# A change to a kernel

A Trainium2 kernel in Tile. Each change is traced through the code before it is run; then its result is given, and at the end why.

## The inputs

From the reference program:

~~~python
D_MODEL = 2048
BATCH = 1
SEQ = 256
DEPTH = 2
GRID_W = 64
CTX_LEN = 256
HEAD_DIM = 128
GDN_HEADS = 8
NA_HEADS = 8
GDN_WIDTH = GDN_HEADS * HEAD_DIM
NA_WIDTH = NA_HEADS * HEAD_DIM
GDN_CONV = 5
GDN_CHUNK = 64
NA_KH = 8
NA_KW = 16
SC_CONV = 3
FFN_HIDDEN = -(-8 * D_MODEL // (3 * 256)) * 256
ROPE_THETA = 10000.0
NORM_EPS = 1e-6
EVEN_SEGS = (GDN_WIDTH, GDN_WIDTH, NA_WIDTH, NA_WIDTH, 2 * GDN_HEADS, 2 * GDN_HEADS, GDN_WIDTH, NA_WIDTH, GDN_WIDTH)
N_CTX_SEGS = 6
kernel_name = 'hybrid_gdn_natten_shortconv_dit'
_drawn_inputs = setup_inputs
def setup_inputs(seed: int = 0) -> dict:
    key = jax.random.key(seed)
    ks = iter(jax.random.split(key, 32))
    n_even, n_odd = (DEPTH + 1) // 2, DEPTH // 2
    f32 = jnp.float32
    d = D_MODEL
    def normal(shape, scale):
        return jax.random.normal(next(ks), shape, f32) * scale
    def gain(shape):
        return 1.0 + normal(shape, 0.02)
    dt = jnp.exp(jax.random.uniform(next(ks), (n_even, 2, GDN_HEADS), f32,
                                    minval=math.log(1e-3), maxval=math.log(1e-1)))
    a_log = jnp.log(jax.random.uniform(next(ks), (n_even, 2, GDN_HEADS), f32, minval=1.0, maxval=16.0))
    mix_w = GDN_WIDTH + NA_WIDTH
    return {
        'x': normal((BATCH, SEQ, d), 1.0),
        'c': normal((BATCH, d), 1.0),
        'ctx': normal((BATCH, CTX_LEN, d), 1.0),
        'c_ctx': normal((d,), 1.0),
        'ada_w': normal((DEPTH, d, 6 * d), 0.5 * d ** -0.5),
        'ada_b': normal((DEPTH, 6 * d), 0.02),
        'norm_mix': gain((DEPTH, d)),
        'norm_ffn': gain((DEPTH, d)),
        'ffn_w_gate': normal((DEPTH, d, FFN_HIDDEN), d ** -0.5),
        'ffn_w_up': normal((DEPTH, d, FFN_HIDDEN), d ** -0.5),
        'ffn_w_down': normal((DEPTH, FFN_HIDDEN, d), FFN_HIDDEN ** -0.5),
        'final_norm': gain((d,)),
        'ev_w_in': normal((n_even, d, sum(EVEN_SEGS)), d ** -0.5),
        'ev_conv': normal((n_even, GDN_CONV, 3 * GDN_WIDTH), GDN_CONV ** -0.5),
        'ev_a_log': a_log,
        'ev_dt_bias': dt + jnp.log(-jnp.expm1(-dt)),
        'ev_gdn_norm': gain((n_even, HEAD_DIM)),
        'ev_rpb': normal((n_even, NA_HEADS, 2 * NA_KH - 1, 2 * NA_KW - 1), 0.1),
        'ev_w_out': normal((n_even, mix_w, d), mix_w ** -0.5),
        'od_w_in': normal((n_odd, d, 3 * d), d ** -0.5),
        'od_conv': normal((n_odd, SC_CONV, d), SC_CONV ** -0.5),
        'od_w_out': normal((n_odd, d, d), d ** -0.5),
    }
def setup_inputs(seed=0):
    import zlib
    import numpy as np
    out = dict(_drawn_inputs(seed))
    spreads = {}
    factors = {'norm_mix': 4.565,
     'norm_ffn': 7.271,
     'final_norm': 2.784,
     'ev_gdn_norm': 8.0,
     'ev_rpb': 8.0}
    for name, (base, spread) in spreads.items():
        noise = np.random.default_rng([zlib.crc32(name.encode()), seed]).standard_normal(out[name].shape)
        drawn = base * np.exp(spread * noise) if base else spread * noise
        out[name] = jnp.asarray(drawn.astype(out[name].dtype))
    for name, factor in factors.items():
        out[name] = (out[name] * factor).astype(out[name].dtype)
    return out
~~~

## The kernel

This version passes the check below. Parts that the changes do not touch are left out, as marked.

~~~python
import math
from contextlib import ExitStack
import numpy as np
import concourse.bass as bass
import concourse.tile as tile
from concourse import mybir
import concourse._compat as _compat
def _warn_once_fixed(msg, *args, **kwargs):
    kwargs.pop("level", None)
_compat.warn_once_per_call_stack = _warn_once_fixed
_compat.log.warn_once_per_call_stack = _warn_once_fixed
try:
# ... lines 13 to 18 left out
OP = mybir.AluOpType
AX = mybir.AxisListType
D = 2048
KT = D // 128
# ... lines 23 to 25 left out
HD = 128
RAW = 4
G2 = 4
XDT = 2
CV = 4
# ... lines 31 to 42 stand in the diff
HEAD = 2
PO = 96
PS0 = 255
PS1 = 160
PS = (PS0, PS1)
RAW2 = 6
SP2 = 4
C_KA, C_VA, C_KB, C_VB, C_AB, C_QA, C_QB, C_ZA = 0, 1024, 2048, 3072, 4096, 4128, 5152, 6176
# ... lines 51 to 87 left out
def body(tc, x, c, ctx, c_ctx, ada_w, ada_b, norm_mix, norm_ffn, ffn_w_gate, ffn_w_up, ffn_w_down,
# ... lines 89 to 91 left out
    PE, ACT, DVE, POOL, SP = nc.tensor, nc.scalar, nc.vector, nc.gpsimd, nc.sync
    PSUM = bass.MemoryType.PSUM
    Stack = ExitStack
# ... lines 95 to 98 left out
        def tile(self, shape, dtype, **kw):
            n = int(np.prod(shape[1:]))
            m = -(-n // 16) * 16
            if m == n:
                return self.p.tile(shape, dtype, **kw)
            t = self.p.tile([shape[0], m], dtype, **kw)[:, 0:n]
            if len(shape) == 2:
                return t
            names = "abcd"[:len(shape) - 1]
            return t.rearrange(f"p ({' '.join(names)}) -> p {' '.join(names)}", **dict(zip(names, shape[1:])))
    def pool(name, bufs=1, stack=root, **kw):
        if kw.get("space") is not bass.MemoryType.DRAM:
            kw.setdefault("reuse_waits", "tile")
        p = stack.enter_context(tc.tile_pool(name=name, bufs=bufs, **kw))
        return p if "space" in kw else Rows(p)
# ... lines 114 to 118 left out
    mm = pool("mm", bufs=4, space=PSUM)
    sm = pool("sm", bufs=2, space=PSUM)
    dram = pool("scratch", space=bass.MemoryType.DRAM)
    def mmt():
        return mm.tile([128, 512], F32, name="mm", tag="mm")
    small = [sm]
    def smt():
        small.append(small.pop(0))
        return small[0].tile([128, 512], F32, name="sm", tag="sm")
# ... lines 128 to 136 left out
    def split(hi, lo, src, eng=None):
        ACT.activation(hi, src, AF.Copy)
        (eng or DVE).tensor_tensor(lo, src, hi, op=OP.subtract)
# ... lines 140 to 149 left out
    cT = cpool.tile([128, 32], F32, name="cT")
# ... lines 151 to 158 left out
    for l_, s_ in ((0, 3), (1, 0), (1, 3)):
        shc[l_, s_] = cpool.tile([128, KT], F32, name=f"sh{l_}{s_}")
        scc[l_, s_] = cpool.tile([128, KT], F32, name=f"sc{l_}{s_}")
    gcol[0, 2] = cpool.tile([128, KT], F32, name="g02")
    for l_, s_ in ((0, 2), (0, 5), (1, 2), (1, 5)):
        row_d[l_, s_] = dram.tile([16, 128], F32, name=f"row{l_}{s_}")
# ... lines 165 to 171 left out
        DVE.tensor_tensor(s, r, r, op=OP.mult)
        DVE.scalar_tensor_tensor(s, s, -0.5, v, op0=OP.mult, op1=OP.mult)
        DVE.scalar_tensor_tensor(r, s, 1.5, r, op0=OP.add, op1=OP.mult)
# ... lines 175 to 177 left out
        raw = wp["pool"].tile([128, nk, W], F32, name="raw", tag="raw", bufs=wp["raw"])
# ... lines 179 to 183 left out
    last_lo = [None]
    def split_w(raw, behind=None):
        hi = wp["pool"].tile([128, 1024], F32R, name="whi", tag="whi", bufs=wp["split"])
        lo = wp["pool"].tile([128, 1024], F32R, name="wlo", tag="wlo", bufs=wp["split"])
        with Stack() as order:
            for ins in behind or ():
                order.enter_context(tc.issue_after(ins.ins))
            acopy(hi, raw)
            last_lo[0] = DVE.tensor_tensor(lo, raw, hi, op=OP.subtract).ins
        return hi, lo
    def w_steps(segs, ks, behind=None):
        W = sum(s[2] for s in segs)
        nk = 1024 // W
        for g in range(0, len(ks), nk):
            assert ks[g + nk - 1] == ks[g] + nk - 1
# ... lines 199 to 204 stand in the diff
            keep.append(s)
            if i < head - 1:
                yield i, []
            elif i < n - TAIL:
                yield i, keep[:]
                keep.clear()
            elif i == n - 1:
                yield i, keep
            else:
                yield i, []
    def tm_stream(segs, ks, lhs, toks, evac, normed=None):
# ... lines 216 to 218 left out
        ps = [[None] * nb for _ in toks]
        for i, group in grouped(((k, (hi, lo) + lhs(k)) for k, hi, lo in w_steps(segs, ks, normed)), len(ks), head):
            last = i == len(ks) - 1
            if not last:
                for ti, t in enumerate(toks if group else ()):
                    for g, (hi, lo, lh, ll) in enumerate(group):
                        first = i < head and g == 0
                        a, b = lh(t), ll(t)
                        for n in range(nb):
                            if first:
                                ps[ti][n] = mmt()
# ... lines 230 to 236 stand in the diff
                        for hi, lo, lh, ll in group:
                            c_ = slice(n * 512, (n + 1) * 512)
                            PE.matmul(ps[ti][n], lh(t), hi[:, c_], start=False, stop=False)
                            PE.matmul(ps[ti][n], lh(t), lo[:, c_], start=False, stop=False)
# ... lines 241 to 252 stand in the diff
                        PE.matmul(ps[f][:, 0:len(ws) * 256], a, h0[:, 0:len(ws) * 256], start=True, stop=False)
# ... lines 254 to 261 stand in the diff
    def ada_done(l, seg, kind, gamma, fs_, p):
        if kind == "sc":
            DVE.scalar_tensor_tensor(scc[l, seg - 1][:, fs_], p, 1.0, gamma[:, fs_], op0=OP.add, op1=OP.mult)
        else:
            DVE.tensor_copy((shc if kind == "sh" else gcol)[l, seg][:, fs_], p)
    def ada_job(pool_, l, seg, kind, gamma=None):
        wr = ada_w[l].rearrange("(k p) n -> p k n", p=128)
        for blk in range(2):
            c0 = seg * D + blk * 1024
            acc = pool_.tile([128, 1024], F32, name="acc", tag="acc", bufs=1)
# ... lines 272 to 274 left out
                raw = pool_.tile([128, 1024], F32, name="araw", tag="araw", bufs=2)
# ... lines 276 to 295 left out
    def ada_mixer(pool_, parts):
        wr = ada_w[0].rearrange("(k p) n -> p k n", p=128)
        blocks = [(seg, kind, gamma, b) for seg, kind, gamma in parts for b in range(4)]
        accs, raws = {}, {}
        def load(i):
# ... lines 301 to 305 left out
            if not k:
                acc = accs[n] = pool_.tile([128, 512], F32, name="acc", tag="acc", bufs=2)
                POOL.memset(acc, 0.0)
                SP.dma_start(acc[0:1, :], ada_b[0:1, c0:c0 + 512])
            raws[i] = pool_.tile([128, 512], F32, name="araw", tag="araw", bufs=AB)
            SP.dma_start(raws[i], wr[:, k, c0:c0 + 512])
        def total(i):
            n, k = divmod(i, KT)
            with tc.issue_after(last_lo[0]):
                DVE.scalar_tensor_tensor(accs[n], raws.pop(i), cT[:, k:k + 1], accs[n], op0=OP.mult, op1=OP.add)
        def close(n):
            seg, kind, gamma, b = blocks[n]
            acc = accs.pop(n)
            p = smt()
            for f in range(4):
                PE.matmul(p[:, f:f + 1], acc[:, f * 128:(f + 1) * 128], ones[:, 0:1], start=True, stop=True)
            ada_done(0, seg, kind, gamma, slice(b * 4, b * 4 + 4), p[:, 0:4])
            if kind == "row" and b == 3:
                p = smt()
                transpose(p[0:16, 0:128], gcol[0, seg])
                g = pool_.tile([16, 128], F32, name="grow", tag="araw", bufs=AB)
                DVE.tensor_copy(g, p[0:16, 0:128])
                SP.dma_start(row_d[0, seg], g)
# ... lines 329 to 338 left out
    def load_row(l, seg):
        r = rpool.tile([128, D], F32, name="row", tag="row", bufs=1)
        src = row_d[l, seg]
        ACT.dma_start(r, bass.AP(tensor=src.tensor, offset=src.offset, ap=[[0, 128], [1, D]]))
        return r
    class Pump:
# ... lines 345 to 357 left out
        def finish(self):
            for _ in self.it:
                pass
            self.done = True
    later = []
    def defer(f, *args):
        later.append((f, args))
    def flush():
# ... lines 366 to 374 stand in the diff
                pump(n)
    hlstk, hcstk = Stack(), Stack()
    hlp = pool("h_lat", stack=hlstk)
    hcp = pool("h_ctx", stack=hcstk)
# ... lines 379 to 386 left out
    def gdt():
        return gdp.tile([128, 512], F32, name="gd", tag="gd")
# ... lines 389 to 416 left out
    wv = ev_w_in[0]
    ks = list(range(KT))
    def lhsh(k):
# ... lines 420 to 426 stand in the diff
                SP.dma_start(raw[:, :, s, :], adr[:, g:g + 4, s, b * 256:(b + 1) * 256])
            for j in range(4):
# ... lines 429 to 437 stand in the diff
                i = s * 2 + f
                PE.matmul(p[:, i * 2:i * 2 + 2], mrow[:, i * 128:(i + 1) * 128], C("sel"), start=True, stop=True)
        kk = slice(2 * b, 2 * b + 2)
        DVE.tensor_tensor(sh0[:, kk, :], p[:, 0:4].rearrange("p (k w) -> p k w", w=2),
                          bT[:, kk, None].to_broadcast([128, 2, 2]), op=OP.add)
# ... lines 443 to 448 stand in the diff
                transpose(p[:, t * 128:(t + 1) * 128], xn[:, t, k * 128:(k + 1) * 128])
            for w in range(2):
                m = sp.tile([128, 256], F32, name="modt", tag="modt", bufs=4)
# ... lines 452 to 457 stand in the diff
            SP.dma_start(xn[:, t, :], src[0, (t % 2) * 128:(t % 2 + 1) * 128, :])
        ss = sp.tile([128, 4], F32, name="ss")
        junk = sp.tile([128, D], F32, name="junk")
# ... lines 461 to 465 left out
        p = smt()
# ... lines 467 to 478 left out
    scale = HD ** -0.5
    kd = dram.tile([128, 4, 8, 128], F32, name="kd")
    vd_ = dram.tile([128, 4, 8, 128], F32, name="vd_")
    kTd = dram.tile([128, 2, 8, 256], F32, name="kTd")
    qTd = dram.tile([128, 8, 256], F32, name="qTd")
    zd = dram.tile([128, 2, 1024], F32, name="zd")
    cosT, sinT = C("cos"), C("sin")
    def hslice(d_, t0, n, q):
        return d_[:, t0:t0 + n, q * 4:q * 4 + 4, :].rearrange("p t h e -> p t (h e)")
    def conv_silu(x_, seqs, ft):
# ... lines 489 to 493 left out
        ACT.activation(o, x_, AF.Copy, scale=tap(2))
        for i in (0, 1, 3, 4):
            a, b = max(0, 2 - i), min(256, 258 - i)
            DVE.scalar_tensor_tensor(ov[:, :, a:b], xv[:, :, a + i - 2:b + i - 2], tap(i), ov[:, :, a:b],
                                     op0=OP.mult, op1=OP.add)
        ACT.activation(o, o, AF.Silu)
        return o
# ... lines 501 to 511 stand in the diff
                cvs[i] = conv_silu(st_[i], n // 2, c0 + q * 4 + i)
            def back(i):
                pt = smt()
                for t in range(n):
                    ins = transpose(pt[:, t * 128:(t + 1) * 128], cvs[i][:, t * 128:(t + 1) * 128])
                    if not t:
                        tc.keep_in_program_order(ins)
                acopy(out_t[:, 0:n, i, :], pt[:, 0:n * 128].rearrange("p (t e) -> p t e", t=n))
                if sums:
                    sq = kvp.tile([128, 128], F32, name="sq", tag="sq", bufs=1)
# ... lines 522 to 530 left out
    def normalise(xt, n, rs_):
        for t in range(n):
# ... lines 533 to 535 left out
            if t < 2:
# ... lines 537 to 545 left out
                DVE.tensor_tensor(x2, x2, r[:, 0], op=OP.add)
    def to_features(dst, src, pst):
        for g in range(2):
            pt = pst()
            for i in range(2):
                for t in range(2):
                    transpose(pt[:, i * 256 + t * 128:i * 256 + (t + 1) * 128], src[:, t, g * 2 + i, :])
            copy(dst[:, g * 2:g * 2 + 2, :], pt.rearrange("p (i e) -> p i e", i=2))
# ... lines 554 to 564 stand in the diff
            rq = rstd(kvp, ss[:, 0:2], [128, 2, 4], 8, 1.0, "rq")
            DVE.tensor_scalar(rq, rq, scale, None, op0=OP.mult)
            normalise(qt, 2, rq)
            for g in range(2):
                qf = kvp.tile([128, 2, 256], F32, name="qf", tag="cv", bufs=CV)
                pt = smt()
                for i in range(2):
# ... lines 572 to 586 stand in the diff
    adap = pool("ada", stack=rstk, side="right")
    gw = pool("gdn", stack=rstk, side="right")
    kvs = Stack()
    kvp = pool("kv", stack=kvs, side="right")
    ACT.dma_start(gnb, ev_gdn_norm[0:1, :].to_broadcast([128, 128]))
# ... lines 592 to 599 stand in the diff
    split(abw[:, :, 0:32], abw[:, :, 32:64], abr)
    pw = smt()
    for w in range(2):
        o = pw[:, w * 256:(w + 1) * 256]
        for k in ks:
            if k:
                PE.matmul(o[0:32], abw[:, k, 0:32], h_lo(w, k), start=False, stop=False)
            PE.matmul(o[0:64], abw[:, k, :], h_hi(w, k), start=k == 0, stop=k == KT - 1)
            if not k:
                PE.matmul(o[0:32], abw[:, k, 0:32], h_lo(w, k), start=False, stop=False)
    abs_ = gw.tile([64, 512], F32, name="abs", tag="m2", bufs=G2)
    acopy(abs_, pw[0:64, :])
    pab = smt()
    for t in range(4):
        PE.matmul(pab[:, t * 32:(t + 1) * 32], abs_[:, t * 128:(t + 1) * 128], C("fold")[0:64, :], start=True, stop=True)
    gsh = [128, 2, 4, 8]
    g_t = epool.tile(gsh, F32, name="g_t")
    beta = epool.tile(gsh, F32, name="beta")
    eg = epool.tile([128, 3, 2, 4, 8], F32, name="eg")
# ... lines 619 to 629 stand in the diff
        DVE.tensor_scalar(z, z, 80.0, None, op0=OP.min)
        ACT.activation(beta, z, AF.Exp)
        DVE.tensor_scalar(beta, beta, 1.0, None, op0=OP.add)
        DVE.reciprocal(beta, beta)
        DVE.tensor_scalar(z, av, -1.0, None, op0=OP.mult)
        DVE.tensor_tensor(z, z, av, op=OP.min)
        ACT.activation(u, z, AF.Exp)
        ACT.activation(ea, alog, AF.Exp)
        DVE.tensor_scalar(z, u, 2.0, None, op0=OP.add)
        DVE.reciprocal(z, z)
        DVE.tensor_tensor(z, z, u, op=OP.mult)
        DVE.tensor_tensor(t2, z, z, op=OP.mult)
# ... lines 642 to 644 left out
        DVE.scalar_tensor_tensor(u, u, 1.0, z, op0=OP.add, op1=OP.mult)
        DVE.tensor_scalar(u, u, 2.0, None, op0=OP.mult)
        DVE.scalar_tensor_tensor(u, av, 0.0, u, op0=OP.max, op1=OP.add)
        for d in range(2):
            DVE.scalar_tensor_tensor(g_t[:, d], u[:, d], -1.0, ea[:, None, d * 8:d * 8 + 8].to_broadcast([128, 4, 8]),
                                     op0=OP.mult, op1=OP.mult)
        pg = smt()
        for kind, ms in enumerate((("le", "ge"), ("gt", "lt"), ("ones", "ones"))):
            for d in range(2):
                PE.matmul(pg[:, kind * 64 + d * 32:kind * 64 + d * 32 + 32], C(ms[d]),
                          g_t[:, d].rearrange("p t h -> p (t h)"), start=True, stop=True)
        ACT.activation(eg.rearrange("p a d t h -> p (a d t h)"), pg[:, 0:192], AF.Exp)
# ... lines 657 to 662 stand in the diff
        return gw.tile([128, 1024], F32, name=name, tag=tag, bufs=bufs)
    def g2(name, bufs=G2):
        return gw.tile([128, 4, 128], F32, name=name, tag="m2", bufs=bufs)
    def decay(d, tt, q):
# ... lines 667 to 669 left out
        pD = gdt()
        for i in range(4):
            PE.matmul(pD[:, i * 128:(i + 1) * 128], gm[:, i, :], C(("le", "ge")[d]), start=True, stop=True)
# ... lines 673 to 679 left out
    def load_feat(tag, src, pool_=None, bufs=1):
# ... lines 681 to 683 left out
    def chunk_matrices(seq):
        t0 = 2 * seq
        n64 = gw.tile([128, 16, 64], F32, name="n64", tag="n64", bufs=1)
        n32 = gw.tile([128, 16, 32], F32, name="n32", tag="n32", bufs=1)
        dgs = g4("dgs", "diag").rearrange("p (n c) -> p n c", n=32)
        for q in range(2):
            ktok = load_tok("ktok", kd, t0, q)
            kT = g4("kT", "kT").rearrange("p (h t) -> p h t", h=4)
            to_features(kT, ktok, gdt)
            SP.dma_start(kTd[:, seq, q * 4:q * 4 + 4, :], kT)
            for ti in range(2):
# ... lines 695 to 706 left out
                for b in range(4):
                    s_ = slice(b * 32, b * 32 + 32)
                    DVE.transpose(dgs[s_, n0:n0 + 4, :], nt[s_, 0, :, s_])
                    acopy(dgs[s_, 16 + n0:20 + n0, :], nt[s_, 1, :, s_])
                for j in range(4):
                    d, i = j % 2, j ^ 1
                    POOL.tensor_copy(n32[j * 32:j * 32 + 32, n0:n0 + 4, :], nt[j * 32:j * 32 + 32, d, :, i * 32:i * 32 + 32])
                for j in range(2):
                    acopy(n64[j * 64:j * 64 + 64, n0:n0 + 4, :], nt[j * 64:j * 64 + 64, j, :, (1 - j) * 64:(2 - j) * 64])
# ... lines 716 to 729 stand in the diff
        sub_tmp = g2("sub_tmp").rearrange("p i e -> p (i e)")
        for j in range(31):
            n = 31 - j
            tmp = sub_tmp[:, 0:n * (j + 1)].rearrange("p (r c) -> p r c", r=n)
            DVE.tensor_tensor(tmp, lsol[:, j + 1:32, j:j + 1].to_broadcast([128, n, j + 1]),
                              zsol[:, j:j + 1, 0:j + 1].to_broadcast([128, n, j + 1]), op=OP.mult)
            DVE.tensor_tensor(zsol[:, j + 1:32, 0:j + 1], zsol[:, j + 1:32, 0:j + 1], tmp, op=OP.subtract)
        DVE.tensor_copy(lsol, zsol.rearrange("p r c -> p c r"))
        dz = dram.tile([2, 4, 2, 2, 8, 1024], F32, name="dz", tag="dz", bufs=2)
# ... lines 739 to 753 stand in the diff
        for b in range(4):
            s_ = slice(b * 32, b * 32 + 32)
# ... lines 756 to 761 stand in the diff
                return slice(b * w, (b + 1) * w)
            def xc(b):
                return slice((b * w) % 64, (b * w) % 64 + w)
# ... lines 765 to 774 stand in the diff
            for n in range(8):
                for d, jb, ib in pairs:
                    PE.matmul(pTv[blk(jb), n, :], Y[blk(ib), n, :], xdT[blk(ib), d * 8 + n, blk(ib)], start=True, stop=True)
            if w == 32:
                pZ = gdt()
                pZv = pZ[:, 0:8 * w].rearrange("p (n c) -> p n c", n=8)
                for n in range(8):
                    for d, jb, ib in pairs:
                        PE.matmul(pZv[blk(ib), n, :], xdT[blk(ib), d * 8 + n, blk(ib)], Y[blk(ib), n, :], start=True, stop=True)
                for d, jb, ib in pairs:
                    DVE.tensor_scalar(xd[blk(ib), d * 8:d * 8 + 8, xc(jb)], pZv[blk(ib)], -1.0, None, op0=OP.mult)
            for d, jb, ib in pairs:
                ACT.activation(xdT[blk(jb), d * 8:d * 8 + 8, blk(ib)], pTv[blk(jb)], AF.Copy, scale=-1.0)
        return xdT
    def scan(q, seq, xdT, AT=None, qT=None, kT=None, o_t=None):
        hs = [q * 4 + i for i in range(4)]
        if kT is None:
            kT = load_feat("kT", kTd[:, seq, q * 4:q * 4 + 4, :])
# ... lines 793 to 795 left out
        for step in range(2):
            for d in range(2):
# ... lines 798 to 826 left out
                if seq or step == 0:
                    vd = g2("vd")
                    for i in range(4):
                        ACT.activation(vd[:, i, :], pY[:, i * 128:(i + 1) * 128], AF.Copy,
                                       scale=brest[:, d, tt, hs[i]:hs[i] + 1])
# ... lines 832 to 836 left out
                    else:
                        for i in range(4):
                            DVE.scalar_tensor_tensor(sv[:, i, :], sv[:, i, :], eg[:, 2, d, tt, hs[i]:hs[i] + 1],
                                                     pS[:, i * 128:(i + 1) * 128], op0=OP.mult, op1=OP.add)
                if not seq:
                    vn = g2("vn")
                    for i in range(4):
                        ACT.activation(vn[:, i, :], pY[:, i * 128:(i + 1) * 128], AF.Copy,
                                       scale=beta[:, d, tt, hs[i]:hs[i] + 1])
                    pA = gdt()
                    for i in range(4):
                        PE.matmul(pA[:, i * 128:(i + 1) * 128], AT[:, d * 8 + ti * 4 + i, :], vn[:, i, :], start=True, stop=True)
                    ov = o_t[:, ti]
# ... lines 850 to 857 stand in the diff
        drive(fm_stream([(wv, C_VA + q * 512, 512)], ks, [0, 1], va_evac(q)))
# ... lines 859 to 866 stand in the diff
        qT = load_feat("qT", qTd[:, q * 4:q * 4 + 4, :], lg, 1)
        kT = load_feat("kT", kTd[:, 0, q * 4:q * 4 + 4, :])
        AT = lg.tile([128, 16, 128], F32, name="AT", tag="AT", bufs=2)
        for ti in range(2):
            tok = slice(ti * 128, ti * 128 + 128)
            pK = gdt()
            for i in range(4):
                PE.matmul(pK[:, i * 128:(i + 1) * 128], kT[:, i, tok], qT[:, i, tok], start=True, stop=True)
            for d in range(2):
                em = decay(d, ti, q)
                DVE.tensor_tensor(em, em, C(("le", "ge")[d])[:, None, :].to_broadcast([128, 4, 128]), op=OP.mult)
                DVE.tensor_tensor(AT[:, d * 8 + ti * 4:d * 8 + ti * 4 + 4, :],
                                  pK.rearrange("p (i e) -> p i e", i=4), em, op=OP.mult)
        return AT
    def latent_quad(q, xdT, AT):
        qT = load_feat("qT", qTd[:, q * 4:q * 4 + 4, :], lg, 1)
        kT = load_feat("kT", kTd[:, 0, q * 4:q * 4 + 4, :])
        o_t = lgo.tile([128, 2, 4, 128], F32, name="o_t", tag="o_t", bufs=2)
        scan(q, 0, xdT, AT, qT, kT, o_t)
        return o_t
    def latent_out(q, o_t):
# ... lines 888 to 893 left out
        ro = rstd(gw, sso, [128, 2, 4], 8, HD, "ro")
# ... lines 895 to 898 left out
        for g in range(2):
            pt = gdt()
            for i in range(2):
# ... lines 902 to 919 stand in the diff
    def stage(dst, n, by=None):
        def f(i, *p):
            st_ = nsp.tile([128, 512], F32, name="nst", tag="nst", bufs=NST)[:, 0:n]
            if by is None:
# ... lines 924 to 937 stand in the diff
    yp = pool("y_na", stack=lgs, side="right")
    for l_, n_ in ((yhi, "yhi3"), (ylo, "ylo3")):
        l_.append(yp.tile([128, 4, 256], F32R, name=n_))
    bandf = C("band")
    turn = [0]
    def nat(h):
        turn[0] ^= 1
        return gdt() if h >= GH and turn[0] else smt()
    def na_scores(h):
        kb = nap.tile([128, 512], F32, name="kb", tag="kb", bufs=2)
        qb = nap.tile([128, 256], F32, name="qb", tag="qb", bufs=2)
        bq = nap.tile([128, 6, 64], F32, name="bq", tag="bq", bufs=2)
        br = nap.tile([128, 6, 64], F32, name="br", tag="br", bufs=1)
# ... lines 951 to 957 stand in the diff
        out_ = []
        for t in range(2):
            p = nat(h)
            PE.matmul(p, qb[:, t * 128:(t + 1) * 128], kb, start=True, stop=False)
            PE.matmul(p[:, 0:256], C("flip"), bq[:, 2 - 2 * t:6 - 2 * t, :].rearrange("p s c -> p (s c)"),
# ... lines 963 to 972 left out
    def na_values(h, ss):
# ... lines 974 to 982 left out
        for j in range(4):
            PE.matmul(po[:, 0:256], vb[:, j, :], PT[:, j, :], start=j == 0, stop=j == 3)
        split(yhi[2 + h // 4][:, h % 4, :], ylo[2 + h // 4][:, h % 4, :], po[:, 0:256])
    def za_evac(ti, n, p):
        o = nsp.tile([128, 512], F32, name="zst", tag="nst", bufs=NST)
# ... lines 988 to 994 stand in the diff
        na_values(h, held)
        held = ahead
    drive(tm_stream([(wv, C_ZA, 1024)], ks, lhsh, [0, 1], za_evac), pump, R_ZA)
    for q in range(2):
        latent_out(q, o_ts[q])
    nastk.close()
    hlstk.close()
    wstk.close()
# ... lines 1003 to 1035 left out
                xt_ = pool_.tile([128, 512], F32, name="xc", tag="xc", bufs=4)
# ... lines 1037 to 1052 left out
    def split_on_the_fly(pool_, src):
        def f(k):
            hi = pool_.tile([128, 256], F32R, name="ahi", tag="ahi", bufs=3)
# ... lines 1056 to 1082 left out
    for half in range(2):
# ... lines 1084 to 1087 left out
    def ffn(l, jobs_fn, n_jobs):
        fs = Stack()
        hp = pool(f"ffn_h{l}", stack=fs)
        hi = hp.tile([128, KT, 256], F32R, name="fhi", tag="fhi", bufs=1)
# ... lines 1092 to 1095 left out
        pump = Pump(jobs, PS[l], n_jobs)
# ... lines 1097 to 1133 left out
        for half in range(2):
# ... lines 1135 to 1148 left out
    pump = Pump([ada_job(adp, 1, 2, "row"), ada_job(adp, 1, 4, "sc", gamma=g_ffn[1])], PO, 64)
# ... lines 1150 to 1154 left out
    for half in range(2):
# ... lines 1156 to 1186 left out
    for half in range(2):
# ... lines 1188 to 1205 left out
def kernel(**inputs):
# ... lines 1207 to 1210 left out
    def give(name, a):
        a = np.ascontiguousarray(a)
        arrays[f"in_{name}_dram"] = a
        args.append(nc.dram_tensor(f"in_{name}_dram", a.shape, mybir.dt.from_np(a.dtype), kind="ExternalInput").ap())
# ... lines 1215 to 1217 left out
    args.append(nc.dram_tensor("out_0_dram", (1, 256, D), F32, kind="ExternalOutput").ap())
# ... lines 1219 to 1222 left out
~~~

## The check

Each version is built for the chip and then run in the instruction-level simulator with its race detector on. The run must end, and the outputs must be finite and agree with the reference within bounds. A version can fail by a data race, a semaphore race, a deadlock, NaN or inf, wrong values, a read of memory that it has not written, or a refusal by the build. The simulator fills memory that was never written with NaN and refuses most reads of bytes that still belong to an earlier tile. Tile gives a tile its slot at its first write; tiles of one tag take their slots in the order in which the code first writes them, while other ready work may be reordered; a deadlock over slots is found when the kernel is built. The race detector takes semaphore waits and drains, with what follows from them, as order. Queue order serves between TensorE's matmuls and transposes, except in the row-tile case below; on another engine it does not order a compute instruction's write after an earlier compute instruction's read, whatever the distance. It also counts as data races, when nothing orders them, two engines on one PSUM bank and 32-partition quadrant, reads included; two matmuls from different row tiles of one tiling mode into one bank and quadrant; and two Pool instructions in which different Q7 cores both read or both write the same 16 partitions, the cores being counted from each operand's start partition. A wait on an engine's compute instruction covers its earlier compute instructions. Most reads of SBUF or PSUM bytes last written under another tensor's name are refused, padding included.

## Change 1, to the kernel above

~~~diff
--- before.py
+++ after.py
@@ -31,12 +31,13 @@
 GH = 6
 YO = (2, 0, 1, 3)
 NPT = 1
+P_INV = (30, 32, 79, 80)
 AB = 6
 AHEAD = 6
 LAG = 3
-R_QB = 1.0
+R_QB = 0.6
 R_KB = 1.8
-R_ZA = 1.8
+R_ZA = 1.5
 R_WO = 2.0
 NST = 2
 TAIL = 2
@@ -199,6 +200,7 @@
             hi, lo = split_w(load_w(segs, ks[g], nk), behind if g // nk in (2, 3) else None)
             for j in range(nk):
                 yield ks[g] + j, hi[:, j * W:(j + 1) * W], lo[:, j * W:(j + 1) * W]
+    last_mm = [None]
     def grouped(steps, n, head=1):
         keep = []
         for i, (k, s) in enumerate(steps):
@@ -230,7 +232,7 @@
                             PE.matmul(ps[ti][n], a, hi[:, n * 512:(n + 1) * 512], start=first, stop=False)
                             PE.matmul(ps[ti][n], a, lo[:, n * 512:(n + 1) * 512], start=False, stop=False)
                         for n in range(nb):
-                            PE.matmul(ps[ti][n], b, hi[:, n * 512:(n + 1) * 512], start=False, stop=False)
+                            last_mm[0] = PE.matmul(ps[ti][n], b, hi[:, n * 512:(n + 1) * 512], start=False, stop=False).ins
             else:
                 for ti, t in enumerate(toks):
                     for n in range(nb):
@@ -241,12 +243,13 @@
                             PE.matmul(ps[ti][n], ll(t), hi[:, c_], start=False, stop=hi is group[-1][0])
                         evac(ti, n, ps[ti][n])
             yield
-    def fm_stream(segs, ks, ws, evac):
-        ps = [None] * 4
+    def fm_stream(segs, ks, ws, evac, bank=None):
+        nf = sum(s[2] for s in segs) // 128
+        ps = [None] * nf
         for i, group in grouped(((k, (k, hi, lo)) for k, hi, lo in w_steps(segs, ks)), len(ks)):
-            for f in range(4):
+            for f in range(nf):
                 if i == 0:
-                    ps[f] = mmt()
+                    ps[f] = (bank or mmt)()
                 for g, (k, hi, lo) in enumerate(group):
                     a, b = hi[:, f * 128:(f + 1) * 128], lo[:, f * 128:(f + 1) * 128]
                     if i == 0:
@@ -254,8 +257,8 @@
                     for j, (wt, mv) in enumerate(((a, h_hi), (a, h_lo), (b, h_hi))):
                         for n, w in enumerate(ws):
                             if j or i:
-                                PE.matmul(ps[f][:, n * 256:(n + 1) * 256], wt, mv(w, k), start=False,
-                                          stop=i == len(ks) - 1 and g == len(group) - 1 and j == 2 and w == ws[-1])
+                                last_mm[0] = PE.matmul(ps[f][:, n * 256:(n + 1) * 256], wt, mv(w, k), start=False,
+                                                       stop=i == len(ks) - 1 and g == len(group) - 1 and j == 2 and w == ws[-1]).ins
                 if i == len(ks) - 1:
                     evac(f, ps[f])
             yield
@@ -366,9 +369,14 @@
         while later:
             f, args = later.pop(0)
             f(*args)
-    def drive(stream, pump=None, n=1):
-        for _ in stream:
-            if later:
+    plan = []
+    steps = [0]
+    def drive(stream, pump=None, n=1, every=1, counts=False):
+        for i, _ in enumerate(stream):
+            steps[0] += counts
+            while counts and plan and plan[0][0] <= steps[0]:
+                plan.pop(0)[1]()
+            if later and i % every == every - 1:
                 f, args = later.pop(0)
                 f(*args)
             if pump:
@@ -420,7 +428,7 @@
         return (lambda t: h_hi(t // 2, k)[:, (t % 2) * 128:(t % 2) * 128 + 128],
                 lambda t: h_lo(t // 2, k)[:, (t % 2) * 128:(t % 2) * 128 + 128])
     def start_block(b):
-        pr = gdt()
+        pr = smt()
         for g in range(0, KT, 4):
             raw = sp.tile([128, 4, 2, 256], F32, name="araw0", tag="araw0", bufs=4)
             for s in range(2):
@@ -429,9 +437,10 @@
                 PE.matmul(pr[32 * j:32 * j + 32, :], cT2[:, g + j, :], raw[:, j].rearrange("p s n -> p (s n)"),
                           start=g == 0, stop=g == KT - 4)
         return pr
-    def start_tokens(b, pr):
+    def start_tokens(b, pr, beside):
         mrow = sp.tile([128, 512], F32, name="mrow", tag="mrow", bufs=2)
         DVE.tensor_copy(mrow, pr)
+        next(beside, None)
         p = smt()
         for s in range(2):
             for f in range(2):
@@ -443,6 +452,7 @@
         DVE.scalar_tensor_tensor(sc0[:, kk, :], p[:, 4:8].rearrange("p (k w) -> p k w", w=2), 1.0,
                                  bT[:, 16 + 2 * b:18 + 2 * b, None].to_broadcast([128, 2, 2]), op0=OP.add, op1=OP.add)
         DVE.tensor_tensor(sc0[:, kk, :], sc0[:, kk, :], g_mix[0][:, kk, None].to_broadcast([128, 2, 2]), op=OP.mult)
+        next(beside, None)
         for k in range(2 * b, 2 * b + 2):
             p = smt()
             for t in range(4):
@@ -452,6 +462,7 @@
                 ACT.activation(m, p[:, w * 256:(w + 1) * 256], AF.Identity, bias=sh0[:, k, w:w + 1], scale=sc0[:, k, w:w + 1])
                 DVE.tensor_copy(h_hi(w, k), m)
                 DVE.tensor_tensor(h_lo(w, k), m, h_hi(w, k), op=OP.subtract)
+            next(beside, None)
     def token_stats():
         for t in range(4):
             src = x if t < 2 else ctx
@@ -501,11 +512,11 @@
     def head_evac(n, q, c0, done, sums):
         st_ = {}
         def f(i_, p):
-            st_[i_] = kvp.tile([128, 512], F32, name="hst", tag="hst", bufs=4)[:, 0:n * 128]
+            st_[i_] = kvp.tile([128, 512], F32, name="hst", tag="hst", bufs=6)[:, 0:n * 128]
             copy(st_[i_], p[:, 0:n * 128])
             if i_ < 3:
                 return
-            out_t = kvp.tile([128, 4, 4, 128], F32, name="hq", tag="hq", bufs=2)
+            out_t = gw.tile([128, 4, 4, 128], F32, name="hq", tag="xdT", bufs=XDT)
             ss = kvp.tile([128, 4, 4], F32, name="hss", tag="hss", bufs=2) if sums else None
             cvs = {}
             def front(i):
@@ -554,11 +565,11 @@
     def ka_evac(q):
         def done(kt, ss):
             normalise(kt, 4, rstd(kvp, ss, [128, 4, 4], 16, 1.0, "rk"))
-            ACT.dma_start(hslice(kd, 0, 4, q), kt.rearrange("p t h e -> p t (h e)"))
+            SP.dma_start(hslice(kd, 0, 4, q), kt.rearrange("p t h e -> p t (h e)"))
         return head_evac(4, q, 0, done, True)
     def va_evac(q):
         def done(vt, ss):
-            ACT.dma_start(hslice(vd_, 0, 4, q), vt.rearrange("p t h e -> p t (h e)"))
+            SP.dma_start(hslice(vd_, 0, 4, q), vt.rearrange("p t h e -> p t (h e)"))
         return head_evac(4, q, 8, done, False)
     def qa_evac(q):
         def done(qt, ss):
@@ -572,15 +583,22 @@
                     for t in range(2):
                         transpose(pt[:, i * 256 + t * 128:i * 256 + (t + 1) * 128], qt[:, t, g * 2 + i, :])
                 copy(qf, pt.rearrange("p (i e) -> p i e", i=2))
-                ACT.dma_start(qTd[:, q * 4 + g * 2:q * 4 + g * 2 + 2, :], qf)
+                SP.dma_start(qTd[:, q * 4 + g * 2:q * 4 + g * 2 + 2, :], qf)
         return head_evac(2, q, 16, done, True)
     sums = start_block(0)
     token_stats()
-    s0 = fm_stream([(wv, C_KA, 512)], ks, [0, 1], ka_evac(0))
+    ka = [ka_evac(q) for q in range(2)]
+    s0 = fm_stream([(wv, C_KA, 512)], ks, [0, 1], ka[0])
+    s1 = fm_stream([(wv, C_KA + 512, 256)], ks, [0, 1], ka[1], gdt)
+    def in_turn(*streams):
+        while True:
+            for s_ in streams:
+                next(s_)
+                yield
+    both = in_turn(s0, s1)
     for b in range(8):
-        start_tokens(b, sums)
+        start_tokens(b, sums, both if b else iter(()))
         if b < 7:
-            next(s0), next(s0)
             sums = start_block(b + 1)
     st.close()
     rstk = Stack()
@@ -592,8 +610,11 @@
     ACT.dma_start(alog, ev_a_log.rearrange("o d h -> o (d h)").to_broadcast([128, 16]))
     ACT.dma_start(dtb, ev_dt_bias.rearrange("o d h -> o (d h)").to_broadcast([128, 16]))
     drive(s0)
+    drive(s1)
     pump = Pump([ada_mixer(adap, [(2, "row", None), (3, "sh", None), (4, "sc", g_ffn[0])])], 1, 1)
-    drive(fm_stream([(wv, C_KA + 512, 512)], ks, [0, 1], ka_evac(1)))
+    drive(fm_stream([(wv, C_KA + 768, 256)], ks, [0, 1], lambda f, p: ka[1](f + 2, p)), every=2)
+    abstk = Stack()
+    abp = pool("ab", stack=abstk)
     abr = gw.tile([128, KT, 32], F32, name="abr", tag="m2", bufs=G2)
     abw = gw.tile([128, KT, 64], F32R, name="abw", tag="ktok", bufs=1)
     ACT.dma_start(abr, wv.rearrange("(k p) n -> p k n", p=128)[:, :, C_AB:C_AB + 32])
@@ -619,11 +640,14 @@
     negegc = epool.tile(gsh, F32, name="negegc")
     brest = epool.tile(gsh, F32, name="brest")
     def gates():
-        w = gw.tile([128, 512], F32, name="gates", tag="m2", bufs=G2)
-        ab = w[:, 0:128].rearrange("p (t s d h) -> p t s d h", t=4, s=2, d=2)
+        w = abp
+        ab = w.tile([128, 4, 2, 2, 8], F32, name="ab")
         DVE.tensor_copy(ab, pab[:, 0:128].rearrange("p (t s d h) -> p t s d h", t=4, s=2, d=2))
-        av, u, z, t2 = (w[:, i:i + 64].rearrange("p (d t h) -> p d t h", d=2, t=4) for i in range(128, 384, 64))
-        ea = w[:, 384:400]
+        av = w.tile(gsh, F32, name="av")
+        u = w.tile(gsh, F32, name="gu")
+        z = w.tile(gsh, F32, name="gz")
+        t2 = w.tile(gsh, F32, name="gt2")
+        ea = w.tile([128, 16], F32, name="ea")
         for d in range(2):
             DVE.tensor_tensor(av[:, d], ab[:, :, 0, d, :], dtb[:, None, d * 8:d * 8 + 8].to_broadcast([128, 4, 8]), op=OP.add)
             DVE.tensor_scalar(z[:, d], ab[:, :, 1, d, :], -1.0, None, op0=OP.mult)
@@ -657,6 +681,7 @@
         DVE.tensor_scalar(negegc, eg[:, 0], -1.0, None, op0=OP.mult)
         DVE.tensor_tensor(brest, eg[:, 1], beta, op=OP.mult)
     gates()
+    abstk.close()
     flush()
     state = gw.tile([128, 2, 8, 128], F32, name="state")
     def g4(name, tag, bufs=1):
@@ -716,14 +741,14 @@
         lsol = g4("lsol", "lsol").rearrange("p (r c) -> p r c", r=32)
         nd64 = dram.tile([128, 16, 64], F32, name="nd64", tag="nd64", bufs=2)
         nd32 = dram.tile([128, 16, 32], F32, name="nd32", tag="nd32", bufs=2)
-        ACT.dma_start(nd64, n64)
-        ACT.dma_start(nd32, n32)
+        SP.dma_start(nd64, n64)
+        SP.dma_start(nd32, n32)
         dl = dram.tile([4, 32, 32, 32], F32, name="dl", tag="dl", bufs=2)
         SP.dma_start(dl.rearrange("b r n c -> (b r) n c"), dgs)
         for b in range(4):
             for d in range(2):
                 p0 = d * 64 + b * 16
-                (SP, ACT)[d].dma_start(lsol[p0:p0 + 16], dl[b, :, d * 16:(d + 1) * 16, :].rearrange("r n c -> n r c"))
+                SP.dma_start(lsol[p0:p0 + 16], dl[b, :, d * 16:(d + 1) * 16, :].rearrange("r n c -> n r c"))
         zsol = g4("zsol", "diag").rearrange("p (r c) -> p r c", r=32)
         POOL.memset(zsol, 0.0)
         POOL.memset(zsol.rearrange("p r c -> p (r c)")[:, ::33], 1.0)
@@ -739,15 +764,16 @@
         for d in range(2):
             for v in range(2):
                 src = (zsol, lsol)[d ^ v][d * 64:(d + 1) * 64].rearrange("p r c -> p (r c)")
-                (SP, ACT)[v].dma_start(dz[v, :, :, d].rearrange("b q t e -> (b q) t e"), src)
+                SP.dma_start(dz[v, :, :, d].rearrange("b q t e -> (b q) t e"), src)
         return nd64, nd32, dz
-    def inverses(parts, q):
-        nd64, nd32, dz = parts
-        n64 = gw.tile([128, 16, 64], F32, name="n64", tag="n64", bufs=1)[:, 0:8, :]
-        n32 = gw.tile([128, 16, 32], F32, name="n32", tag="n32", bufs=1)[:, 0:8, :]
-        SP.dma_start(n64, nd64[:, q * 8:q * 8 + 8, :])
-        SP.dma_start(n32, nd32[:, q * 8:q * 8 + 8, :])
-        xd = g4("xd", "diag").rearrange("p (n c) -> p n c", n=16)
+    def load_offdiag(parts):
+        n64 = gw.tile([128, 16, 64], F32, name="n64", tag="n64", bufs=1)
+        n32 = gw.tile([128, 16, 32], F32, name="n32", tag="n32", bufs=1)
+        SP.dma_start(n64, parts[0])
+        SP.dma_start(n32, parts[1])
+        return n64, n32
+    def load_diag(dz, q):
+        xd = g4("xd", "kT" if q else "diag").rearrange("p (n c) -> p n c", n=16)
         xdT = gw.tile([128, 16, 128], F32, name="xdT", tag="xdT", bufs=XDT)
         POOL.memset(xd, 0.0)
         POOL.memset(xdT, 0.0)
@@ -756,6 +782,10 @@
             c_ = slice((b % 2) * 32, (b % 2) * 32 + 32)
             for v, m_ in ((0, xd[s_, :, c_]), (1, xdT[s_, :, s_])):
                 SP.dma_start(m_, dz[v, b, q].rearrange("d t (r c) -> r (d t) c", r=32))
+        return xd, xdT
+    def inverses(off, diag, q):
+        n64, n32 = (t[:, q * 8:q * 8 + 8, :] for t in off)
+        xd, xdT = diag
         for w, nn in ((32, n32), (64, n64)):
             pairs = [(d, 2 * pr + d, 2 * pr + 1 - d) for d in range(2) for pr in range(64 // w)]
             def blk(b):
@@ -765,10 +795,13 @@
             Y = g2("Y").rearrange("p i e -> p (i e)")[:, 0:8 * w].rearrange("p (n c) -> p n c", n=8)
             pY = gdt()
             pYv = pY[:, 0:8 * w].rearrange("p (n c) -> p n c", n=8)
-            for n in range(8):
-                for d, jb, ib in pairs:
-                    PE.matmul(pYv[blk(ib), n, :], nn[blk(jb), n, :], xd[blk(jb), d * 8 + n, xc(jb)],
-                              start=True, stop=True)
+            with Stack() as order:
+                if w == 32:
+                    order.enter_context(tc.issue_after(last_mm[0]))
+                for n in range(8):
+                    for d, jb, ib in pairs:
+                        PE.matmul(pYv[blk(ib), n, :], nn[blk(jb), n, :], xd[blk(jb), d * 8 + n, xc(jb)],
+                                  start=True, stop=True)
             acopy(Y, pYv)
             pT = gdt()
             pTv = pT[:, 0:8 * w].rearrange("p (n c) -> p n c", n=8)
@@ -850,8 +883,6 @@
                     DVE.tensor_tensor(ov, ov, pA.rearrange("p (i e) -> p i e", i=4), op=OP.add)
                 visited.add(tt)
     parts = chunk_matrices(1)
-    xdTs = [inverses(parts, q) for q in range(2)]
-    parts = chunk_matrices(0)
     for q in range(2):
         drive(fm_stream([(wv, C_QA + q * 512, 512)], ks, [0], qa_evac(q)))
     for q in range(2):
@@ -859,8 +890,8 @@
     flush()
     kvs.close()
     lgs = Stack()
+    nsp = pool("stage", stack=lgs, side="right")
     lgo = pool("gdn_out", stack=lgs, side="right")
-    nsp = pool("stage", stack=lgs, side="right")
     lga = Stack()
     lg = pool("gdn_lat", stack=lga, side="right")
     def latent_scores(q):
@@ -902,18 +933,26 @@
                 for t in range(2):
                     transpose(pt[:, i * 256 + t * 128:i * 256 + (t + 1) * 128], o_t[:, t, g * 2 + i, :])
             split(yhi[q][:, g * 2:g * 2 + 2, :], ylo[q][:, g * 2:g * 2 + 2, :], pt.rearrange("p (i e) -> p i e", i=2))
-    for q in range(2):
-        scan(q, 1, xdTs[q])
-    xdTs = [inverses(parts, q) for q in range(2)]
-    ATs = [latent_scores(q) for q in range(2)]
-    o_ts = [latent_quad(q, xdTs[q], ATs[q]) for q in range(2)]
-    lga.close()
-    yp = pool("y", stack=lgs, side="right")
-    yhi, ylo = [], []
-    for g in range(3):
-        for l_, n_, tag in ((yhi, "yhi", "diag"), (ylo, "ylo", "lsol")):
-            l_.append(gw.tile([128, 4, 256], F32R, name=n_, tag=tag, bufs=1) if g == 2 else
-                      yp.tile([128, 4, 256], F32R, name=f"{n_}{g}"))
+    xdTs = []
+    off = load_offdiag(parts)
+    diag = [load_diag(parts[2], q) for q in range(2)]
+    def first_inverse():
+        xdTs.append(inverses(off, diag[0], 0))
+    def second_inverse():
+        nonlocal parts, off, diag
+        xdTs.append(inverses(off, diag[1], 1))
+        parts = chunk_matrices(0)
+        for q in range(2):
+            scan(q, 1, xdTs[q])
+        xdTs.clear()
+        off = load_offdiag(parts)
+        diag = [load_diag(parts[2], q) for q in range(2)]
+    def latents():
+        xdTs.append(inverses(off, diag[1], 1))
+        ATs = [latent_scores(q) for q in range(2)]
+        o_ts.extend(latent_quad(q, xdTs[q], ATs[q]) for q in range(2))
+    o_ts = []
+    plan += [(P_INV[0], first_inverse), (P_INV[1], second_inverse), (P_INV[2], first_inverse), (P_INV[3], latents)]
     kb_d = dram.tile([128, 8, 512], F32, name="kb_d")
     vb_d = dram.tile([128, 4, 1024], F32, name="vb_d")
     qb_d = dram.tile([128, 8, 256], F32, name="qb_d")
@@ -924,14 +963,21 @@
                 copy(st_, p[-1][:, 0:n])
             else:
                 ACT.activation(st_, p[-1][:, 0:n], AF.Copy, scale=by)
-            ACT.dma_start(dst(i), st_)
+            SP.dma_start(dst(i), st_)
         return f
     for q in range(2):
-        drive(fm_stream([(wv, C_QB + q * 512, 512)], ks, [0], stage(lambda f: qb_d[:, q * 4 + f, :], 256, scale)), pump, R_QB)
+        drive(fm_stream([(wv, C_QB + q * 512, 512)], ks, [0], stage(lambda f: qb_d[:, q * 4 + f, :], 256, scale)), pump, R_QB, counts=True)
     for q in range(2):
-        drive(fm_stream([(wv, C_KB + q * 512, 512)], ks, [0, 1], stage(lambda f: kb_d[:, q * 4 + f, :], 512)), pump, R_KB)
+        drive(fm_stream([(wv, C_KB + q * 512, 512)], ks, [0, 1], stage(lambda f: kb_d[:, q * 4 + f, :], 512)), pump, R_KB, counts=True)
         drive(tm_stream([(wv, C_VB + q * 512, 512)], ks, lhsh, [0, 1, 2, 3],
-                        stage(lambda t: vb_d[:, t, q * 512:(q + 1) * 512], 512)), pump, R_KB)
+                        stage(lambda t: vb_d[:, t, q * 512:(q + 1) * 512], 512)), pump, R_KB, counts=True)
+    lga.close()
+    yp = pool("y", stack=lgs, side="right")
+    yhi, ylo = [], []
+    for g in range(3):
+        for l_, n_, tag in ((yhi, "yhi", "diag"), (ylo, "ylo", "lsol")):
+            l_.append(gw.tile([128, 4, 256], F32R, name=n_, tag=tag, bufs=1) if g == 2 else
+                      yp.tile([128, 4, 256], F32R, name=f"{n_}{g}"))
     hcstk.close()
     nastk = Stack()
     nap = pool("na", stack=nastk)
@@ -951,7 +997,7 @@
         for half in range(2):
             src = bass.AP(tensor=ev_rpb.tensor, offset=ev_rpb.offset + h * 465 + (5 - half) * 31 + 15 - 63,
                           ap=[[1, 64], [31, 6], [1, 64]])
-            ACT.dma_start(br[half * 64:half * 64 + 64], src)
+            SP.dma_start(br[half * 64:half * 64 + 64], src)
         SP.dma_start(kb, kb_d[:, h, :])
         SP.dma_start(qb, qb_d[:, h, :])
         DVE.tensor_tensor(bq, br, bandf[:, None, :].to_broadcast([128, 6, 64]), op=OP.add)
@@ -988,7 +1034,7 @@
         ACT.activation(o, p, AF.Silu)
         ov = o.rearrange("p (h e) -> p h e", h=4)
         DVE.tensor_tensor(ov, ov, gnb[:, None, :].to_broadcast([128, 4, 128]), op=OP.mult)
-        ACT.dma_start(zd[:, ti, n * 512:(n + 1) * 512], o)
+        SP.dma_start(zd[:, ti, n * 512:(n + 1) * 512], o)
     held = na_scores(0)
     for h in range(8):
         ahead = na_scores(h + 1) if h < 7 else None
~~~

### Trace

1. Hunks in order.
- Constants: `P_INV = (30, 32, 79, 80)`, and `R_QB`, `R_ZA` lowered.
- `last_mm` records a matmul in `tm_stream` and `fm_stream`. `fm_stream` takes `bank` and counts `nf` from the segments.
- `drive` gains `plan`, `steps`, `every`, `counts`.
- `start_block` moves its bank from `gdt()` to `smt()`; `start_tokens` advances `beside`.
- `head_evac`: `hst` goes to 6 slots, `hq` moves from `kvp` to tag `xdT` of `gw`.
- K is streamed as 512, then 256 in `gd` banks beside it, then 256 alone.
- `gates` uses a new pool `ab`.
- Many DMAs move from ACT to SP.
- `inverses` splits into `load_offdiag`, `load_diag`, `inverses`; `xd` for q=1 uses tag `kT`; an `issue_after` is added.
- Scan work moves into `plan` callbacks; `nsp` and `lgo` swap; `lga.close()` and `yp` move later.

2. Does every callback fire? Each counted stream has 16 ks and yields once per k. QB covers steps 1–32, KB0 33–48, VB0 49–64, KB1 65–80, VB1 81–96. Step 30 is QB1 at i=13, 32 is QB1 at i=15, 79 is KB1 at i=14, 80 is KB1 at i=15. All four run before `lga.close()`, so `lg` is open in `latents`, and `o_ts` is filled before `latent_out`. At 32 and 80 the four `mm` banks have been evacuated, since `evac(f, ps[f])` precedes the `yield`.

3. Does a K stream read `h_hi(w, k)` before it is written? Block b=0 gets `iter(())`. For b≥1 there are four `next` calls: two before the k loop and one after each of two ks. `in_turn` gives s0 k, s1 k, s0 k+1, s1 k+1. At b=1 these are k=0,1, written in b=0; at b=4, k=6,7; at b=7, k=12,13, written in b=6. That is 28 calls, 14 per stream, so neither generator ends inside `in_turn`. i=13 is below n-TAIL=14, so no group is held back. i=14 and 15 run in `drive(s0)` and `drive(s1)`, after `kvp` and `gw` exist. The evacuation closures therefore find both names bound.

4. PSUM in the start phase. `mm` has 4 banks, `sm` 2, `gd` the remainder. s0 holds four `mm` banks and s1 holds two `gd` banks through the loop. Could a third `gd` request wait on them? The printed start code has only `start_block` as a former `gdt` user, and it now takes `smt`. `pr` holds one `sm` slot until `DVE.tensor_copy(mrow, pr)`, before `start_tokens` asks for another. `token_stats` takes `p = smt()` while `pr` is live; that is the second slot. Whether it takes more is in left-out lines. A statistics tile released before the next request fits two slots.

5. Weight slots with two streams interleaved. s0 has W=512, nk=2; s1 has W=256, nk=4. Live split tiles: one for s0 and one for s1 at any moment, for example s0 k=2,3 with s1 k=0..3. At k=4 both old tiles have had their last matmul issued before the new ones are first written. At the tail s1 holds k=12..15 while s0 takes 14,15. Two slots suffice; `wp["split"]` itself stands in left-out lines. `raw` is consumed inside `split_w` at once.

6. `hst` with 6 slots. s0 evacuates four and s1 two: six live at most. The third stream's two need s0's slots back. Pops before that evacuation: one after s0's last step, two in `drive(s1)`, and with `every=2` seven at i=1,3,…,13: ten. Four fronts, four backs and a done make at least nine jobs; the exact enqueueing is left out, but each front, which releases its `hst`, comes before the back that reads its `cvs[i]`. Features 0,1 come from s1 and 2,3 from `ka[1](f + 2, p)`, so `if i_ < 3: return` lets the job run only when all four are stored. After `gates()`, `flush()` empties the queue before QA, and 16 pops per QA or VA stream cover the next.

7. `hq` on tag `xdT`. Shape `[128, 4, 4, 128]` is 2048 floats, equal to `[128, 16, 128]`. Order of first writes: ka0, ka1, qa0, qa1, va0, va1, then `load_diag` q=0 and q=1. Old `inverses` before QA were removed, so no `xdT` matrix is live during QA or VA. `flush()` before `kvs.close()` issues all `done` DMAs, so the two slots are released by code already issued. For n=2 only `out_t[:, 0:n]` is written and read.

8. Does `xd` under `kT` block anything? `load_diag(parts[2], 1)` holds `kT` from before QB until `inverses(off, diag[1], 1)` at step 32. Then `chunk_matrices(0)` takes `kT` twice, and `scan(q, 1)` loads `kT`. Only afterwards does the second `load_diag` take it again. At 79 `first_inverse` touches only `diag`; at 80 `latents` first runs `inverses(off, diag[1], 1)`, then `latent_scores` loads `kT`. No request precedes the last reader in code order. `diag`, `n64` and `n32` follow the same pattern: `chunk_matrices(0)` comes after both inverses of sequence 1. The `xdT` slots are refilled only after both scans.

9. Are the values the same? `load_offdiag` loads all 16 matrices and `t[:, q * 8:q * 8 + 8, :]` selects the former half. `nonlocal parts, off, diag` names bindings of `body`, and `first_inverse` reads the updated ones at call time. Scan order stays sequence 1 for both q, then sequence 0, so `state` is carried as before. `kd` and `vd_` are complete after `flush()`, as is `qTd`.

10. `issue_after(last_mm[0])`: it is set to `.ins` of a matmul already issued in QB or KB (at 79, i=14 has an empty group, so it is the one of i=13). The edge points backwards in program order, and that matmul needs nothing from the inverse. The inverse writes `gd` banks while the stream writes `mm` banks. Within `pYv` the output quadrants `blk(ib)` belong to distinct row blocks: for w=32 jb=0→ib=1, 2→3, 1→0, 3→2, so no two row tiles share a bank and quadrant.

11. `gates` operands. `ab` has 128 columns, `av`, `gu`, `gz`, `gt2` 64 each, `ea` 16: all multiples of 16, so `Rows.tile` returns whole tiles. Every one is written before its read: `ab` by the copy from `pab`, `ea` by `AF.Exp` of `alog`. The pool sits on top of the left stack and closes before any other left pool opens or closes. It costs about 1.6 KiB while `kv` loses 16 KiB of `hq` and gains 4 KiB.

12. Right stack: `nsp`, `lgo`, `lg`; `lga.close()` removes the top, then `y` opens. All three already coexisted. `yhi`/`ylo` for g=2 on `diag`/`lsol` are first written after `latents`, whose last use of `diag` is the step-80 phase. Stage DMAs on SP stay plain copies, legal there; the Trainium skill says SP and ACT issue to the same 16 DMA engines, and the ordering is by tracked dependencies, not by the queue.

13. Lower pump rates: QB 19.2, KB/VB 115.2, ZA 24 against 32, 115.2 and 28.8 before. If the job is longer than that, the remainder depends on later calls in left-out lines. `finish` exists and drains `self.it`; both totals fall short of 192 products, so completion did not rest on these rates if one pump unit is one product.

14. Weighing: nothing printed fails. The riskiest new access is `xd` for q=1 in the `kT` slot, held across QB; it closes on `xdTs.append(inverses(off, diag[1], 1))` standing before `chunk_matrices(0)` and before `latent_scores`. Residual risk is a slot cycle through left-out lines, in the start-phase `smt` use or the split-slot count. The forecast is a pass.

Verdict before the run: it passes the check (chance of passing: 77 in 100).

### Result

The version passed the check. It also gave the right result on a Trainium2 chip.

## Why change 1 passed

A near version deadlocked:

~~~text
DeadlockException: Deadlock detected!
Tile acc_6075 (needed by I-6076, InstMemset from kernel.py::309) is waiting for a slot of tag 'acc' (without tag= or offset=, a tile's tag is its name) of pool 'ada' (bufs=2); all of that tag's slots are held by acc_5626, acc_5804.
Tile sm_3295 (needed by I-3296, InstMatmult from kernel.py::149) is waiting for a slot of tag 'sm' (without tag= or offset=, a tile's tag is its name) of pool 'sm' (bufs=2); all of that tag's slots are held by sm_3214, sm_3258.
Tile hq_3139 (needed by I-3217, InstActivation from kernel.py::136) is waiting for a slot of tag 'xdT' of pool 'gdn' (bufs=2); all of that tag's slots are held by xdT_2260, xdT_2423.
[cut]
~~~

From that version to this one (the hunks that bear on the fault; 8 others are left out):

~~~diff
--- before.py
+++ after.py
@@ -759,11 +767,12 @@
                 SP.dma_start(dz[v, :, :, d].rearrange("b q t e -> (b q) t e"), src)
         return nd64, nd32, dz
-    def inverses(parts, q):
-        nd64, nd32, dz = parts
-        n64 = gw.tile([128, 16, 64], F32, name="n64", tag="n64", bufs=1)[:, 0:8, :]
-        n32 = gw.tile([128, 16, 32], F32, name="n32", tag="n32", bufs=1)[:, 0:8, :]
-        SP.dma_start(n64, nd64[:, q * 8:q * 8 + 8, :])
-        SP.dma_start(n32, nd32[:, q * 8:q * 8 + 8, :])
-        xd = g4("xd", "diag").rearrange("p (n c) -> p n c", n=16)
+    def load_offdiag(parts):
+        n64 = gw.tile([128, 16, 64], F32, name="n64", tag="n64", bufs=1)
+        n32 = gw.tile([128, 16, 32], F32, name="n32", tag="n32", bufs=1)
+        SP.dma_start(n64, parts[0])
+        SP.dma_start(n32, parts[1])
+        return n64, n32
+    def load_diag(dz, q):
+        xd = g4("xd", "kT" if q else "diag").rearrange("p (n c) -> p n c", n=16)
         xdT = gw.tile([128, 16, 128], F32, name="xdT", tag="xdT", bufs=XDT)
         POOL.memset(xd, 0.0)
@@ -774,4 +783,8 @@
             for v, m_ in ((0, xd[s_, :, c_]), (1, xdT[s_, :, s_])):
                 SP.dma_start(m_, dz[v, b, q].rearrange("d t (r c) -> r (d t) c", r=32))
+        return xd, xdT
+    def inverses(off, diag, q):
+        n64, n32 = (t[:, q * 8:q * 8 + 8, :] for t in off)
+        xd, xdT = diag
         for w, nn in ((32, n32), (64, n64)):
             pairs = [(d, 2 * pr + d, 2 * pr + 1 - d) for d in range(2) for pr in range(64 // w)]
@@ -868,6 +884,4 @@
                 visited.add(tt)
     parts = chunk_matrices(1)
-    xdTs = [inverses(parts, q) for q in range(2)]
-    parts = chunk_matrices(0)
     for q in range(2):
         drive(fm_stream([(wv, C_QA + q * 512, 512)], ks, [0], qa_evac(q)))
@@ -920,16 +934,24 @@
                     transpose(pt[:, i * 256 + t * 128:i * 256 + (t + 1) * 128], o_t[:, t, g * 2 + i, :])
             split(yhi[q][:, g * 2:g * 2 + 2, :], ylo[q][:, g * 2:g * 2 + 2, :], pt.rearrange("p (i e) -> p i e", i=2))
-    for q in range(2):
-        scan(q, 1, xdTs[q])
-    xdTs = [inverses(parts, q) for q in range(2)]
-    ATs = [latent_scores(q) for q in range(2)]
-    o_ts = [latent_quad(q, xdTs[q], ATs[q]) for q in range(2)]
-    lga.close()
-    yp = pool("y", stack=lgs, side="right")
-    yhi, ylo = [], []
-    for g in range(3):
-        for l_, n_, tag in ((yhi, "yhi", "diag"), (ylo, "ylo", "lsol")):
-            l_.append(gw.tile([128, 4, 256], F32R, name=n_, tag=tag, bufs=1) if g == 2 else
-                      yp.tile([128, 4, 256], F32R, name=f"{n_}{g}"))
+    xdTs = []
+    off = load_offdiag(parts)
+    diag = [load_diag(parts[2], q) for q in range(2)]
+    def first_inverse():
+        xdTs.append(inverses(off, diag[0], 0))
+    def second_inverse():
+        nonlocal parts, off, diag
+        xdTs.append(inverses(off, diag[1], 1))
+        parts = chunk_matrices(0)
+        for q in range(2):
+            scan(q, 1, xdTs[q])
+        xdTs.clear()
+        off = load_offdiag(parts)
+        diag = [load_diag(parts[2], q) for q in range(2)]
+    def latents():
+        xdTs.append(inverses(off, diag[1], 1))
+        ATs = [latent_scores(q) for q in range(2)]
+        o_ts.extend(latent_quad(q, xdTs[q], ATs[q]) for q in range(2))
+    o_ts = []
+    plan += [(P_INV[0], first_inverse), (P_INV[1], second_inverse), (P_INV[2], first_inverse), (P_INV[3], latents)]
     kb_d = dram.tile([128, 8, 512], F32, name="kb_d")
     vb_d = dram.tile([128, 4, 1024], F32, name="vb_d")
~~~

The place that could most easily have broken is the tag `xdT` of `gw`, with `XDT = 2` slots. Change 1 puts `hq` there: `out_t = gw.tile([128, 4, 4, 128], F32, name="hq", tag="xdT", bufs=XDT)`.

In the near version `xdTs = [inverses(parts, q) for q in range(2)]` stood before the QA and VA streams. It filled both slots with matrices whose last reader, `scan(q, 1, xdTs[q])`, came after those streams. A QA or VA `hq` therefore asked for a slot that only later code could free. The message names the pair: `hq_3139` waits while `xdT_2260` and `xdT_2423` hold the tag. The `sm` and `acc` waits are likely consequences.

The passing version removes that early call. `load_diag` now runs after `flush()` has issued the last `hq` readers. In `second_inverse` both scans precede the next `load_diag` pair, so each slot's readers precede its next first write.

The deciding rule, from the check's account of Tile and the message, is that same-tag tiles take slots in code order at first write. A held slot must be freed by work that does not need the waiting tile. The near version yielded no program; the passing one also gave the right result on the chip.

The trace in hindsight. Step 7 decided it: it lists the order of `xdT` first writes and cites the removed early `inverses`. Step 14 instead ranked the `kT` hold riskiest; the near run points to `xdT`.

Step 8, "touches only `diag`": `first_inverse` also reads `n64` and `n32` through `off`, and the q=0 `xdT`; it writes `Y` and takes `gd` banks.

Step 12, "last use of `diag` is the step-80 phase": in the printed lines it is the q=0 `xd` at step 79; at 80 `diag[1]` sits in `kT`.

Steps 4, 5 and 6 rested partly on left-out lines (`token_stats`, `wp["split"]`, job order). Step 13 guessed the pump unit. The pass settles the build's slot doubts, not those guessed details.

To carry over. When a tile moves onto a tag shared with longer-lived tiles, list that tag's first writes in code order and, wherever all of the tag's slots are held, check that an earlier holder can be freed by work that does not need the waiting tile.
